# A change to a kernel

A Trainium2 kernel in raw Bass. Each change is traced through the code before it is run; then its result is given, and at the end why.

## The inputs

From the reference program:

~~~python
D_MODEL = 1024
BATCH = 1
SEQ = 512
DEPTH = 1
DEC_BATCH = 8
DEC_SEQ = 4
PAST_LEN = 256
PAGE_SIZE = 128
GDN_HEADS = 8
GDN_HEAD_DIM = 64
GDN_WIDTH = GDN_HEADS * GDN_HEAD_DIM
CONV_WIDTH = 4
CONV_DIM = 3 * GDN_WIDTH
GDN_CHUNK = 64
FOX_HEADS = 8
FOX_HEAD_DIM = 64
FOX_WIDTH = FOX_HEADS * FOX_HEAD_DIM
Q_BLOCK = 128
N_EXPERTS = 64
N_GROUPS = 8
TOPK_GROUPS = 4
TOP_K = 8
EXPERT_FF = 256
SHARED_FF = 256
ROUTED_SCALE = 2.5
DEEPNORM_ALPHA = (2.0 * DEPTH) ** 0.25
DEEPNORM_BETA = (8.0 * DEPTH) ** -0.25
LN_EPS = 1e-5
RMS_EPS = 1e-6
IN_SIZES = (CONV_DIM, GDN_WIDTH, GDN_HEADS, GDN_HEADS, FOX_WIDTH, FOX_WIDTH, FOX_WIDTH, FOX_HEADS, D_MODEL, D_MODEL)
N_IN = sum(IN_SIZES)
kernel_name = 'hybrid_gdn_fox_moe_deepnorm_adaln_step'
~~~

The reference program's inputs, by name, type and shape:

~~~text
x_prompt: float32 [1, 512, 1024]
x_sample: float32 [8, 4, 1024]
c_prompt: float32 [1, 1024]
c_sample: float32 [8, 1024]
cache_k: float32 [1, 20, 128, 8, 64]
cache_v: float32 [1, 20, 128, 8, 64]
cache_logf: float32 [1, 20, 128, 8]
state_ssm: float32 [1, 8, 8, 64, 64]
state_conv: float32 [1, 8, 3, 1536]
page_table: int32 [8, 2]
w_ada: float32 [1, 1024, 6144]
b_ada: float32 [1, 6144]
w_in: float32 [1, 1024, 5656]
conv_w: float32 [1, 4, 1536]
gdn_a_log: float32 [1, 8]
gdn_dt_bias: float32 [1, 8]
gdn_norm_g: float32 [1, 64]
fox_f_bias: float32 [1, 8]
w_branch_a: float32 [1, 512, 1024]
w_branch_b: float32 [1, 512, 1024]
w_out: float32 [1, 1024, 1024]
ln1_g: float32 [1, 1024]
ln1_b: float32 [1, 1024]
w_router: float32 [1, 1024, 64]
router_bias: float32 [1, 64]
w_gate: float32 [1, 64, 1024, 256]
w_up: float32 [1, 64, 1024, 256]
w_down: float32 [1, 64, 256, 1024]
ws_gate: float32 [1, 1024, 256]
ws_up: float32 [1, 1024, 256]
ws_down: float32 [1, 256, 1024]
ln2_g: float32 [1, 1024]
ln2_b: float32 [1, 1024]
~~~

## The kernel

This version passes the check below. Parts that the changes do not touch are left out, as marked.

~~~python
import numpy as np
import concourse.bass as bass
from concourse import mybir
F32 = mybir.dt.float32
I32 = mybir.dt.int32
U32 = mybir.dt.uint32
ALU = mybir.AluOpType
ACT = mybir.ActivationFunctionType
AX = mybir.AxisListType
P = 128
D = 1024
KD = D // P
# ... lines 13 to 16 left out
NT = PT + 1
# ... lines 18 to 32 left out
QUAD = 32
# ... lines 34 to 39 left out
HEAVY, THREE, WIDE, PAIRED, SMALL = 8, 20, 32, 40, 50
FIXED, NPAIR = (0, 1), 5
NF, LISTED = len(FIXED), PAIRED + NPAIR
# ... lines 43 to 46 left out
RX, RY = 4, 4
UNITS, LOADS = [], []
def segments(size, *loads_rows):
    owner = [load for load, rows in loads_rows for _ in range(rows // size)]
    return [(slice(size * i, size * i + size), load) for i, load in enumerate(owner)]
# ... lines 52 to 67 left out
for i in range(NF):
    LOADS.append(None)
    UNITS.append((LISTED + i, segments(P, (i, P))))
for kind in spread(dict(X=8, W=12, T=12, N=NPAIR), 3, 0):
# ... lines 72 to 82 left out
    elif kind == "T":
        r = next(three)
        LOADS += [r, SMALL + r - THREE]
        UNITS.append((r, segments(QUAD, (n, 96), (n + 1, QUAD))))
# ... lines 87 to 90 left out
NU = len(UNITS)
LAST_UNIT = {load: u for u, (_, parts) in enumerate(UNITS) for _, load in parts}
class Tick:
    live = []
    def __init__(self, nc, name):
        self.sem, self.n = nc.alloc_semaphore(name), 0
        Tick.live.append(self)
    def inc(self, ins, by=1):
        ins.then_inc(self.sem, by)
        self.n += by
        return self.n
# ... lines 102 to 105 left out
def build(nc, A, O):
    Tick.live.clear()
    sb = nc.alloc_sbuf_tensor("arena", [P, 53200], F32)
    bank = [nc.alloc_psum_tensor(f"bank{i}", [P, 512], F32) for i in range(8)]
# ... lines 110 to 150 left out
    selP, selS, sel9 = const(P), const(NS_TOK), const(QUAD)
# ... lines 152 to 161 left out
    x16_at = c + KD * QUAD
    cT, w24 = const(KD, QUAD), const(KD, 24)
# ... lines 164 to 180 left out
    for i, name in enumerate(("ga", "gb", "ga", "gb")):
# ... lines 182 to 231 left out
    def mod_product(pe, i, out):
        w = arrived(pe, i)
        for k in range(KD):
            q = slice(QUAD * (k % 4), QUAD * (k % 4) + QUAD)
            mm = nc.tensor.matmul(out[q, :], cT[:, k, :], w[:, k, :], start=k < 4, stop=k >= 4)
        return mm
    with nc.Block() as block:
        @block.gpsimd
        def _(pool):
# ... lines 241 to 249 left out
            fill(sel9, (0.0, 1.0), *((ne, -QUAD * j, 1, [[-1, QUAD]]) for j in range(4)))
            fill(selP, (0.0, 1.0), *((ne, -QUAD * j, 1, [[0, P]]) for j in range(4)))
            fill(selS.rearrange("p (b t) -> p b t", b=DB), (0.0, 1.0), *((ne, -QUAD * j - 1, 1, [[-1, DB], [0, DS]]) for j in range(4)))
# ... lines 253 to 282 left out
        def _(act):
# ... lines 284 to 289 left out
            for t in range(NT):
                n = TOKS[t]
                for half in range(2):
                    act.wait_ge(xT_mm.sem, 2 * t + half + 1)
                    src = bank[4 + (2 * t + half) % 4][:, 0:4 * n].rearrange("p (k n) -> p k n", k=4)
                    xT_sb.inc(nc.scalar.copy(hT[:, 4 * half:4 * half + 4, t * P:t * P + n], src))
# ... lines 296 to 388 left out
    QUARTERS = [(slice(QUAD * q, QUAD * q + QUAD), slice(P * q, P * q + P)) for q in range(4)]
# ... lines 390 to 402 left out
    with nc.Block() as block:
# ... lines 404 to 469 left out
        def _(act):
# ... lines 471 to 475 left out
            def take_values(t):
                act.wait_ge(fv_mm.sem, t + 1)
                for rows, cols in QUARTERS if t == PT else [(slice(0, P), slice(0, W))]:
                    ins = nc.scalar.copy(v_tm[0:TOKS[t], t, cols], bank[t][rows, 0:cols.stop - cols.start])
# ... lines 480 to 606 left out
    def conv_in(act, m, half):
        run, seqs = windows(pre[m % 2])
        src = filled(act, ("in", m, half))
        if half == 0:
            if m >= 2:
                act.wait_ge(conv_sum.sem, m - 1)
            read(("in", m, 0), nc.scalar.copy(run[:, CONV - 1:CONV - 1 + HALF], src[:, 0:HALF]))
            return
        step = chained(act, ach)
        step(nc.scalar.copy(run[:, CONV - 1 + HALF:PRE], src[:, 0:SEQ - HALF]))
        step(nc.scalar.copy(seqs[:, :, 0:CONV - 1], histT[:, m, 0:NH].rearrange("p (b i) -> p b i", b=DB)))
        read(("in", m, 1), nc.scalar.copy(seqs[:, :, CONV - 1:], src[:, SEQ - HALF:HALF].rearrange("p (b t) -> p b t", b=DB)))
# ... lines 619 to 656 left out
    def load_pages(sp, b):
        for g in range(NPG):
            page = sp.value_load(A["page_table"][b:b + 1, g:g + 1], min_val=0, max_val=NPHYS - 1)
            for i, name in enumerate(("cache_k", "cache_v")):
# ... lines 661 to 663 left out
    with nc.Block() as block:
        @block.tensor
        def _(pe):
# ... lines 667 to 699 left out
            for j, (t, h) in enumerate(JOBS):
# ... lines 701 to 742 left out
        def _(dve):
# ... lines 744 to 760 left out
            for j, (t, h) in enumerate(JOBS):
# ... lines 762 to 775 left out
        def _(act):
            def take_oT(t):
                src = filled(act, ("oT", t))
                read(("oT", t), nc.scalar.copy(oTb[:, :, t * P:(t + 1) * P], src.ap().rearrange("p (c n) -> p c n", c=CW)))
# ... lines 780 to 789 left out
            read("history", nc.scalar.copy(histT, src[:, 0:CT * (NH + CONV)].rearrange("p (m n) -> p m n", m=CT)))
# ... lines 791 to 793 left out
            for j, (t, h) in enumerate(JOBS):
# ... lines 795 to 800 left out
                pT_sb.inc(nc.scalar.copy(probT[j % 2][:, 0:t + 1, :].rearrange("p s n -> p (s n)"), bank[2 + j % 2][:, 0:n]))
# ... lines 802 to 838 left out
    with nc.Block() as block:
# ... lines 840 to 927 left out
        def _(act):
            def take(b):
# ... lines 930 to 932 left out
                for i in range(2):
                    ins = nc.scalar.copy(kT[b % 2][:, 2 * i:2 * i + 2, :], bank[i].ap().rearrange("p (c n) -> p c n", c=2))
# ... lines 935 to 956 left out
            st_sb.inc(nc.scalar.copy(oTb[:, :, SEQ:TOK], bank[4][:, 384:512].rearrange("p (c n) -> p c n", c=CW)))
# ... lines 958 to 1017 left out
    mod_d = nc.dram_tensor("later_modulation", (QUAD, 4 * D), F32).ap()
# ... lines 1019 to 1036 left out
    GROUP_OF = {p: i for i, p in enumerate(GROUPS)}
    ends, next_piece = {}, [0]
    slab_end = [None] * len(LATER)
    def later_piece(pe, p):
# ... lines 1041 to 1059 left out
        if kind == "raw":
            for k in range(KD):
                q = slice(QUAD * (k % 4), QUAD * (k % 4) + QUAD)
# ... lines 1063 to 1077 left out
    def later_out(act, place):
        while fill_rd.n < ends[place]:
# ... lines 1080 to 1083 left out
            if p[0] == "raw":
                if p[1]:
                    act.wait_ge(fill_mm.sem, GROUP_OF[("rows", p[1] - 1)] + 1)
                fill_rd.inc(nc.scalar.copy(raw, src.ap()))
            elif p[0] == "rows":
# ... lines 1089 to 1091 left out
                fill_rd.inc(nc.scalar.copy(mrow, src[:, 0:P]))
# ... lines 1093 to 1095 left out
            else:
# ... lines 1097 to 1100 left out
                fill_rd.inc(nc.scalar.copy(stage[j % 2][:, half * HALF:(half + 1) * HALF], src[:, 0:HALF]))
# ... lines 1102 to 1104 left out
    with nc.Block() as block:
# ... lines 1106 to 1144 left out
        def _(act):
            step = chained(act, ach)
            step(nc.scalar.copy(ab[:, :, 0], beta[0:NS_TOK, PT, :]))
# ... lines 1148 to 1150 left out
            for i in range(3):
                cn_sb.inc(nc.scalar.copy(cnew_rows[:, 512 * i:512 * i + 512], bank[3 + i][0:n, :]))
            later_out(act, "squares")
            act.wait_ge(g_sb.sem, 1)
            step(nc.scalar.copy(nF_odd[:, 0:SEQ], bank[1][0:H, :]))
# ... lines 1156 to 1185 left out
    S = at(T2 + 6656, CW, HD)
# ... lines 1187 to 1211 left out
    with nc.Block() as block:
        @block.tensor
        def _(pe):
# ... lines 1215 to 1217 left out
            def keys_and_decays(t):
# ... lines 1219 to 1221 left out
                for i, s in enumerate(srcs):
# ... lines 1223 to 1279 left out
            def weighted_rows(t):
# ... lines 1281 to 1287 left out
                for h in range(H):
                    for ch, c in enumerate(CHUNKS):
# ... lines 1290 to 1422 left out
        def _(act):
            def keys_and_decays(t):
# ... lines 1425 to 1428 left out
                for i in range(4):
                    dst = gqT_of[t % 2] if i == 3 else trT[:, i]
                    tr_sb.inc(nc.scalar.copy(dst, bank[i].ap().rearrange("p (c n) -> p c n", c=CW)))
# ... lines 1432 to 1441 left out
                xp_made.inc(nc.scalar.copy(xp, i16))
                for b in range(4):
                    rows, cols = slice(32 * b, 32 * b + 16), slice(32 * (b % 2) + 16, 32 * (b % 2) + 32)
                    ach.inc(nc.scalar.copy(Lm_of[0][rows, :, cols], LT[rows, :, cols]))
                for b in range(2):
                    rows, cols = slice(64 * b, 64 * b + 32), slice(32, 64)
                    ins = nc.scalar.copy(Lm_of[1][rows, :, cols], LT[rows, :, cols])
# ... lines 1449 to 1452 left out
            def scales_to_psum(t):
                ach.inc(nc.scalar.copy(by_psum[:, 0:2], gs[:, 1:3, t, :]))
                by_in.inc(nc.scalar.copy(by_psum[:, 2], beta[:, t, :]))
            def take_T(t):
                for hb in range(2):
                    act.wait_ge(t_mm.sem, 2 * t + hb + 1)
                    t_sb.inc(nc.scalar.copy(Tm[:, 4 * hb:4 * hb + 4, :], bank[hb][:, 0:256].rearrange("p (h n) -> p h n", h=4)))
            def take_P1(t, l):
                k = 2 * (NL * t + l)
                for hb in range(2):
                    act.wait_ge(p1_mm.sem, k + hb + 1)
                    p1_sb.inc(nc.scalar.copy(P1[:, 4 * hb:4 * hb + 4, :], bank[hb][:, 0:256].rearrange("p (h n) -> p h n", h=4)))
            later_out(act, "state before")
            keys_and_decays(0)
            for t in range(PT):
# ... lines 1468 to 1479 left out
                for ch, c in enumerate(CHUNKS):
# ... lines 1481 to 1604 left out
    with nc.Block() as block:
# ... lines 1606 to 1639 left out
        def _(act):
            act.wait_ge(ro_sum.sem, 1)
            ro_root.inc(nc.scalar.activation(ro, ro, ACT.Sqrt))
            for t in range(NT):
                n = TOKS[t]
                act.wait_ge(onT_mm.sem, t + 1)
                onT_sb.inc(nc.scalar.copy(oTa[:, :, t * P:t * P + n], bank[t % 2][:, 0:CW * n].rearrange("p (c n) -> p c n", c=CW)))
# ... lines 1647 to 1706 left out
    with nc.Block() as block:
        @block.tensor
        def _(pe):
            pe.wait_ge(branch_in[0].sem, 16)
            for m in range(KD):
                for w, tick, free, rhs, b0 in ((wba, ya_mm, ta_done, oTa, 0), (wbb, yb_mm, tb_done, oTb, 4)):
# ... lines 1713 to 1715 left out
                    if m >= 2:
                        pe.wait_ge(free.sem, m - 1)
                    tick.inc(feature_major(w, m, rhs, bank[b:b + 2], CW))
        @block.gpsimd
        def _(pool):
# ... lines 1721 to 1733 left out
            step(pool.affine_select(out=c4, in_=c4, compare_op=ALU.is_ge, fill=0.0, base=-1, pattern=[[0, 4], [1, QUAD]], channel_multiplier=-1))
            step(pool.iota(sort_id, pattern=[[1, 1]], base=0, channel_multiplier=1, **fl))
            step(pool.iota(sort_id[0:NF], pattern=[[1, 1]], base=int(LAST), channel_multiplier=1, **fl))
            for rows, cap in ((E, float(P)), (E - NF, 32.0), (SMALL, 64.0), (WIDE, 96.0), (THREE, 128.0), (HEAVY, 192.0)):
# ... lines 1738 to 1763 left out
        def _(dve):
# ... lines 1765 to 1778 left out
            def sample_token_values():
                dve.wait_ge(gch.sem, gch.n)
                for q in range(1, 4):
                    rows = tokval[QUAD * q:QUAD * q + QUAD, PT, :]
                    tokval_made.inc(nc.vector.tensor_scalar(rows, rows, float(2 * q - QUAD * TOPK * q), None, ALU.add))
            for m in range(KD - 1):
                dve.wait_ge(sg_done.sem, m + 1)
                for i, (y, out, b0, tick) in enumerate(((ya_mm, ta, 0, ta_done), (yb_mm, tb, 4, tb_done))):
# ... lines 1787 to 1802 left out
    TWO = [(slice(64 * i, 64 * i + QUAD), slice(256 * i, 256 * i + 256)) for i in range(2)]
# ... lines 1804 to 1810 left out
    wo_mm, wo_read, var_done, root_done, x1_done = (Tick(nc, n) for n in (
        "out_projection", "out_projection_read", "variance_done", "deviation_done", "x1_done"))
# ... lines 1813 to 1820 left out
    def load_expert(sp, n, e, gu, dn):
        both = gate_up_slot(n)
        for name, dst, tick in (("w_gate", both[:, 0], gu), ("w_up", both[:, 1], gu), ("w_down", down_slot(n), dn)):
            if name == "w_gate" and n >= RG:
                sp.wait_ge(gu_mm.sem, LAST_UNIT[n - RG] + 1)
            if name == "w_down" and n >= RD:
                sp.wait_ge(d_mm.sem, LAST_UNIT[n - RD] + 1)
# ... lines 1828 to 1839 left out
        step(nc.vector.tensor_copy(from_rows, floor_f))
        return nc.vector.tensor_copy(to_rows, slots_f)
    ranked = at(X0 + 12800, LC, p=E)
    twice, quad = at(X0 + 13568, 2, 64, p=E), at(X0 + 13696, 4, QUAD, p=E)
    units_f, floor_f = at(T2, NU), at(T2 + NU, NU)
    to_rows, from_rows = at(T2 + 2 * NU, NU, dt=U32), at(T2 + 3 * NU, NU, dt=U32)
    Xg = [at(X0 + 6144 + D * i, D) for i in range(3)] + [at(X0 + 5120, D)]
    XT = [at(X0 + 11520 + D * i, KD, P) for i in range(2)]
    Yb = [at(X0 + 13568, D), at(X0 + 14592, D), at(WS0, D), at(WS0 + D, D)]
    hid = [at(WS0 + 2 * D + FF * i, FF) for i in range(2)]
    hidT = [at(WS0 + 2 * D + 512 + FF * i, 2, P) for i in range(2)]
    lng2, lnb2 = at(WS0 + 3 * D, D), at(WS0 + 4 * D, D)
    ov_f, ov_floor = at(T2 + 4 * NU, 1), at(T2 + 4 * NU + 1, 1)
    ov_to, ov_from = at(T2 + 4 * NU + 2, 1, dt=U32), at(T2 + 4 * NU + 3, 1, dt=U32)
    BESIDE = {2: 0, 3: 1, 4: 2, 5: 3, 8: 4}
    sd_low, s_low = Tick(nc, "shared_down_low"), Tick(nc, "shared_folded_low")
    NPE = 6
    Y_OF = [u % 2 if u < max(BESIDE) + 3 else u % RY for u in range(NU)]
    y_turn = lambda u: 16 * Y_OF[:u].count(Y_OF[u])
    halves = lambda off: (at(off, 4, D), at(off + 4 * D, 4, D))
    rows8 = [halves(8 * D * i) for i in range(3)] + [(at(X0 + 5120, 4, D), at(X0 + 11520, 4, D))]
    acc = [at(T2, D), at(T2 + D, D)]
    diag = [at(d0 + 512 + P * i, P) for i in range(2 * NPE)]
    st2 = [at(d0 + 512 + 2 * P * NPE + 16 * i, 16) for i in range(2)]
    TAIL = [PT, 0, 1, 2, 3]
    first_hot = [[at(T1 + 1024 + P * (NF * t + i), P) if t < PT else at(T2 + 1024 + P * i, P) for i in range(NF)] for t in range(NT)]
    places, place_in = at(T2 + 1280, P), at(T2 + 1408, NT, NF)
    first_val = [at(T2 + 1408 + NF * NT + NT * i, NT) for i in range(NF)]
    assert T2 + 1408 + 2 * NF * NT <= WS0 and NF * PT * P <= 1024
    row_buffer = lambda u: Yb[u] if u < NF else Xg[(u - NF) % RX]
    rows_s = at(T2 + 2 * D, 2, D)
    assert T2 + 4 * D <= WS0 + 3 * D
    assert DN_SLOT[4] + 2048 <= T2 and T2 + 2 * D <= WS0 + 3 * D and max(GU_SLOT) + SLOT <= X0
    gl = [Tick(nc, f"gate_up_loaded{i}") for i in range(RG)]
    dl = [Tick(nc, f"down_loaded{i}") for i in range(RD)]
    sel_done, pos_mm, pos_rd, addr_done = (Tick(nc, n) for n in ("choice_done", "positions", "positions_read", "addresses_done"))
    tot_done, cnt_mm, hot_done, sort_mm, over_done, cum_mm, row_done, tab_mm, tab_done, order_done = (Tick(nc, n) for n in (
        "totals_done", "counts", "rank_one_hot", "sorted_experts", "overflow_units", "overflow_sums", "overflow_rows", "table_product",
        "table_done", "order_done"))
    su_mm, s_silu, s_hid, sT_mm, sT_sb, sd_mm, s_fold, gates_done = (Tick(nc, n) for n in (
        "shared_up", "shared_silu", "shared_hidden", "shared_hiddenT_in_psum", "shared_hiddenT_copied", "shared_down", "shared_folded",
        "gates_done"))
    scat, tab_out, ord_out, lists_in = (Tick(nc, n) for n in ("entries_scattered", "table_stored", "order_stored", "lists_gathered"))
    dup_done, unit_mm, unit_done = (Tick(nc, n) for n in ("lists_doubled", "unit_rows_in_psum", "unit_rows_done"))
    places_made, first_made, first_mm, first_done = (Tick(nc, n) for n in ("places_made", "first_one_hots", "first_rows_in_psum", "first_rows_done"))
# ... lines 1885 to 1892 stand in the diff
        "late_weights", "late_rows", "late_tokens", "late_scattered", "late_turn", "late_pool_turn"))
    ov_c1, ov_c2, ov_c3, ov_c4, ov_idx = (Tick(nc, n) for n in ("late_floor", "late_rounded_up", "late_rounded", "late_from", "late_rows_ready"))
    ov_xt, ov_xa, ov_xv, ov_gu, ov_s, ov_h, ov_ht, ov_hs, ov_d, ov_ya, ov_yv = (Tick(nc, n) for n in (
        "late_xT_in_psum", "late_xT_low", "late_xT_high", "late_gate_up", "late_silu", "late_hidden", "late_hiddenT_in_psum",
        "late_hiddenT", "late_down", "late_y_low", "late_y_high"))
    after_late = {n: Tick(nc, f"late_units_passed_{n}") for n in ("sp", "pe", "act", "dve", "pool")}
    y_ld = [[Tick(nc, f"expert_rows_loaded{t}_{h}") for h in range(2)] for t in range(NT)]
    diag_done, sum_mm, sum_rd, var2, root2, y_done = (Tick(nc, n) for n in (
        "gate_diagonals", "rows_summed", "sum_read", "variance2_done", "deviation2_done", "y_done"))
    def gather_rows(into, rows):
        return nc.gpsimd.indirect_dma_start(out=into, out_offset=None, in_=h2_d, in_offset=bass.IndirectOffsetOnAxis(ap=rows, axis=0),
                                            bounds_check=TOK - 1, oob_is_err=False)
    def scatter_rows(rows, of):
        return nc.gpsimd.indirect_dma_start(out=y_d, out_offset=bass.IndirectOffsetOnAxis(ap=rows, axis=0), in_=of, in_offset=None,
                                            bounds_check=TOK * TOPK - 1, oob_is_err=False)
    def transpose_rows(half, of):
        for k in range(4):
            kk = 4 * half + k
            mm = nc.tensor.transpose(bank[half][:, k * P:(k + 1) * P], of[:, kk * P:(kk + 1) * P], ident)
        return mm
    def gate_up(out, x, parts):
        for k in range(KD):
            for rows, n in parts:
                mm = nc.tensor.matmul(out[rows].rearrange("p (a n) -> p a n", a=2), x[:, k, rows], gate_up_slot(n)[:, :, k, :],
                                      start=k == 0, stop=k == KD - 1)
        return mm
    def down_half(out, half, h, parts):
        for k in range(2):
            for rows, n in parts:
                mm = nc.tensor.matmul(out[rows, :], h[:, k, rows], down_slot(n)[:, k, 512 * half:512 * half + 512], start=k == 0, stop=k == 1)
        return mm
    one = [(slice(0, P), 0)]
    def late_units(eng, name, unit):
        eng.wait_ge(tab_out.sem, 32)
        n = eng.value_load(count_d, min_val=0, max_val=OVER)
        with eng.If(n > 0):
            with eng.Fori(0, OVER) as i:
                with eng.If(n > i):
                    unit(i)
            eng.sem_inc(after_late[name].sem, 1)
        eng.sem_inc(after_late[name].sem, 1)
    with nc.Block() as block:
        @block.sync
        def _(sp):
            def load_shared(dst, name):
# ... lines 1938 to 1945 left out
            for n, e in enumerate(FIXED):
# ... lines 1947 to 1962 left out
            for t in TAIL:
                n = TOKS[t]
                if t == PT:
                    src = y_d[SEQ * TOPK:TOK * TOPK, :].rearrange("(i q c) d -> q i (c d)", q=4, c=2)
                    for q in range(4):
                        y_ld[t][0].inc(sp.dma_start(rows_s[QUAD * q:QUAD * q + QUAD].rearrange("p c d -> p (c d)"), src[q]), 16)
# ... lines 1969 to 1972 left out
            for i, t in enumerate(TAIL):
# ... lines 1974 to 1978 left out
        def _(pe):
# ... lines 1980 to 2055 left out
            def first_rows():
                pe.wait_ge(first_made.sem, NT)
                for i in range(NF):
# ... lines 2059 to 2070 left out
                    if depth[0]:
                        wo_mm.inc(mm)
            out_rows(1, 0, 1)
            for t in range(PT - 1):
                h2_transposes(t)
                out_rows(t + 2, 0)
                logits(t)
                out_rows(t + 2, 1)
                if t < 2:
                    place(t)
            h2_transposes(3)
            up(0, 0, 1)
            place(2)
            logits(3)
            up(0, 1, KD)
            h2_transposes(4)
            up(1, 0, 1)
            logits(4)
            up(1, 1, 3)
            place(3)
            up(1, 3, 6)
            place(4)
            up(1, 6, KD)
            counts()
            up(2, 0, 2)
            sort()
            up(2, 2, KD)
            overflow_sums()
            first_rows()
            up(3)
            table()
            up(4)
            def shared_step(kind, t):
                n = TOKS[t]
                if kind == "hiddenT":
                    pe.wait_ge(s_fold.sem, t) if t else pe.wait_ge(unit_done.sem, 1)
                    for k in range(2):
                        mm = nc.tensor.transpose(bank[7][:, k * n:(k + 1) * n], shS[t][0:n].rearrange("p (f k) -> p k f", k=2)[:, k, :], ident[0:n, 0:n])
                    sT_mm.inc(mm)
                    return
                half = 0 if kind == "low" else 1
                if half:
                    pe.wait_ge(s_low.sem, t + 1)
                else:
                    pe.wait_ge(sT_sb.sem, t + 1)
                    pe.wait_ge(shw.sem, 48)
# ... lines 2117 to 2134 stand in the diff
                if u >= 2:
                    pe.wait_ge(a_done.sem, u - 1)
                gate_up(bank[2 + u % 2], XT[u % 2], parts).then_inc(gu_mm.sem, 1)
            def hiddenT(u):
                pe.wait_ge(a_done.sem, u + 1)
                if u:
                    pe.wait_ge(at_sb2.sem, u)
                for k in range(2):
                    mm = nc.tensor.transpose(bank[4][:, k * P:(k + 1) * P], hid[u % 2].rearrange("p (f k) -> p k f", k=2)[:, k, :], ident)
                mm.then_inc(at_mm.sem, 1)
            def down_of(u):
                parts = UNITS[u][1]
                pe.wait_ge(at_sb2.sem, u + 1)
                for _, n in parts:
                    pe.wait_ge(dl[n % RD].sem, 16 * (n // RD + 1))
                for half, free in enumerate((y_a, y_v)):
                    if u:
                        pe.wait_ge(free.sem, u)
# ... lines 2153 to 2159 stand in the diff
                    hiddenT(u - 1)
                if u - 1 in BESIDE:
                    shared_step("high", BESIDE[u - 1])
                gate_up_of(u)
# ... lines 2164 to 2176 stand in the diff
            hiddenT(NU - 1)
            down_of(NU - 1)
            pe.wait_ge(y_a.sem, NU)
            pe.wait_ge(y_v.sem, NU)
            def late(i):
                pe.wait_ge(ov_g.sem, i * 16 + 16)
                transpose_rows(0, Xg[0])
                transpose_rows(1, Xg[0]).then_inc(ov_xt.sem, 1)
                pe.wait_ge(ov_xa.sem, i + 1)
                pe.wait_ge(ov_xv.sem, i + 1)
                pe.wait_ge(ov_w.sem, i * 48 + 48)
                gate_up(bank[2], XT[0], one).then_inc(ov_gu.sem, 1)
                pe.wait_ge(ov_h.sem, i + 1)
                for k in range(2):
                    mm = nc.tensor.transpose(bank[4][:, k * P:(k + 1) * P], hid[0].rearrange("p (f k) -> p k f", k=2)[:, k, :], ident)
                mm.then_inc(ov_ht.sem, 1)
                pe.wait_ge(ov_hs.sem, i + 1)
                for half in range(2):
                    mm = down_half(bank[5 + half], half, hidT[0], one)
                mm.then_inc(ov_d.sem, 1)
            late_units(pe, "pe", late)
            for i, t in enumerate(TAIL):
                n = TOKS[t]
                pe.wait_ge(diag_done.sem, 8 + NPE * i)
                if t == PT:
                    pe.wait_ge(y_ld[t][0].sem, 64)
                    for c in range(2):
                        for half in range(2):
                            mm = nc.tensor.matmul(bank[half][0:n, :], diag[c][:, 0:n], rows_s[:, c, 512 * half:512 * half + 512],
                                                  start=c == 0, stop=c == 1)
                    sum_mm.inc(mm)
                    continue
                if i >= 2:
                    pe.wait_ge(sum_rd.sem, i - 1)
                for k in range(NPE):
                    if k % 4 == 0:
                        pe.wait_ge(y_ld[t][k // 4].sem, 16)
                    for half in range(2):
                        mm = nc.tensor.matmul(bank[2 * (i % 2) + half][0:n, :], diag[NPE * (i % 2) + k][0:n, 0:n],
                                              rows8[t][k // 4][0:n, k % 4, 512 * half:512 * half + 512], start=k == 0, stop=k == NPE - 1)
                sum_mm.inc(mm)
        @block.scalar
        def _(act):
            load_mod(act, gtb, 0, gtb_load)
            act.wait_ge(mT_last.sem, 1)
# ... lines 2222 to 2229 left out
                root_done.inc(nc.scalar.activation(v, v, ACT.Sqrt))
            def take_h2T(t):
                n = TOKS[t]
                for half in range(2):
                    act.wait_ge(h2T_mm.sem, 2 * t + half + 1)
                    src = bank[2 + half][:, 0:4 * n].rearrange("p (k n) -> p k n", k=4)
                    if t == PT:
                        h2T_sb.inc(nc.scalar.copy(hT_s[:, 4 * half:4 * half + 4, :].rearrange("p k (q n) -> p k q n", q=4),
                                                  src.unsqueeze(2).to_broadcast([P, 4, 4, n])))
                        continue
                    h2T_sb.inc(nc.scalar.copy(hT[:, 4 * half:4 * half + 4, t * P:t * P + n], src))
            def scores(t):
                act.wait_ge(lg_mm.sem, t + 1)
                sig_done.inc(nc.scalar.activation(sig[:, t, :], bank[LG_BANK[t]][:, 0:E], ACT.Sigmoid))
            def shared_silu(t):
                n = TOKS[t]
                act.wait_ge(su_mm.sem, t + 1)
                s_silu.inc(nc.scalar.activation(shS[t][0:n], bank[UP_BANK[t]][0:n, 0:FF], ACT.Silu))
            def shared_hiddenT(t):
                n = TOKS[t]
                act.wait_ge(sT_mm.sem, t + 1)
                if t:
                    act.wait_ge(sd_mm.sem, t)
                sT_sb.inc(nc.scalar.copy(shT[:, :, 0:n], bank[7][:, 0:2 * n].rearrange("p (k n) -> p k n", k=2)))
            def store_table():
                act.wait_ge(tab_done.sem, 2)
                tab_out.inc(act.dma_start(over_d, tab_i), 16)
                tab_out.inc(act.dma_start(count_d, count_i[0:1]), 16)
            deviation(0)
            deviation(1)
            take_h2T(0)
            scores(0)
            deviation(2)
            take_h2T(1)
            scores(1)
            take_h2T(2)
            deviation(3)
            scores(2)
            take_h2T(3)
            scores(3)
            deviation(4)
            take_h2T(4)
            scores(4)
            shared_silu(0)
            shared_silu(1)
# ... lines 2275 to 2285 stand in the diff
                    act.wait_ge(at_mm.sem, u - 1)
                nc.scalar.activation(hid[u % 2], bank[2 + u % 2][:, 0:FF], ACT.Silu).then_inc(silu_d.sem, 1)
            def y_low(u):
                act.wait_ge(d_mm.sem, u + 1)
# ... lines 2290 to 2307 stand in the diff
                    l2_load.inc(act.dma_start(lng2, A["ln2_g"].broadcast_to([P, D])), 16)
                    l2_load.inc(act.dma_start(lnb2, A["ln2_b"].broadcast_to([P, D])), 16)
            y_low(NU - 1)
            def late(i):
                act.wait_ge(ov_xt.sem, i + 1)
                nc.scalar.copy(XT[0][:, 0:4, :], bank[0].ap().rearrange("p (k n) -> p k n", k=4)).then_inc(ov_xa.sem, 1)
                act.wait_ge(ov_gu.sem, i + 1)
                nc.scalar.activation(hid[0], bank[2][:, 0:FF], ACT.Silu).then_inc(ov_s.sem, 1)
                act.wait_ge(ov_d.sem, i + 1)
                nc.scalar.copy(Yb[0][:, 0:512], bank[5][:, :]).then_inc(ov_ya.sem, 1)
            late_units(act, "act", late)
            def diagonals(i):
                if i >= 2:
                    act.wait_ge(sum_mm.sem, i - 1)
                if TAIL[i] == PT:
                    for c in range(2):
                        for q in range(4):
                            rows = slice(QUAD * q, QUAD * q + QUAD)
                            diag_done.inc(nc.scalar.mul(diag[c][rows, 0:QUAD], ident[rows, rows], gates[rows, PT, 2 * q + c:2 * q + c + 1]))
                    return
                for k in range(NPE):
                    diag_done.inc(nc.scalar.mul(diag[NPE * (i % 2) + k], ident, gates[:, TAIL[i], k:k + 1]))
            def root(i):
                act.wait_ge(var2.sem, i + 1)
                v = st2[i % 2][0:TOKS[TAIL[i]], 13:14]
                root2.inc(nc.scalar.activation(v, v, ACT.Sqrt))
            act.wait_ge(all_rows.sem, 1)
            act.wait_ge(gates_done.sem, 1)
            diagonals(0)
            diagonals(1)
            for i in range(NT):
                root(i)
                if i + 2 < NT:
                    diagonals(i + 2)
        @block.gpsimd
        def _(pool):
            def enter(t, k):
                scat.inc(nc.gpsimd.indirect_dma_start(out=list_rows, out_offset=bass.IndirectOffsetOnAxis(ap=adi[:, t, k:k + 1], axis=0),
                                                      in_=tokval[:, t, k:k + 1], in_offset=None), 16)
            pool.wait_ge(side_store.sem, 16)
            for t in range(NT):
                pool.wait_ge(addr_done.sem, t + 1)
                for k in range(TOPK if t < PT else 2):
                    enter(t, k)
                if t == 0:
                    pool.wait_ge(wo_mm.sem, 2 * NT)
                    fl = dict(allow_small_or_imprecise_dtypes=True)
                    places_made.inc(pool.iota(places, pattern=[[1, P]], base=0, channel_multiplier=0, **fl))
                    for i in range(NF):
                        places_made.inc(pool.iota(first_val[i], pattern=[[P * TOPK, NT]], base=TOPK - 1 - FILL, channel_multiplier=TOPK, **fl))
            pool.wait_ge(h2_store.sem, 16 * NT)
            pool.wait_ge(first_done.sem, 1)
            for u in range(NF):
                gather_rows(row_buffer(u), from_rows[:, LISTED + u:LISTED + u + 1]).then_inc(first_ld[u].sem, 16)
            pool.wait_ge(order_done.sem, 2)
            pool.wait_ge(x1_done.sem, NT)
            pool.wait_ge(scat.sem, scat.n)
            lists_in.inc(nc.gpsimd.indirect_dma_start(out=ranked, out_offset=None, in_=list_d,
# ... lines 2366 to 2372 stand in the diff
                pool.wait_ge(y_a.sem, u + 1)
                pool.wait_ge(y_v.sem, u + 1)
                col = UNITS[u][0]
                scatter_rows(to_rows[:, col:col + 1], Yb[Y_OF[u]]).then_inc(y_out[Y_OF[u]].sem, 16)
            pool.wait_ge(unit_done.sem, 1)
            pool.wait_ge(su_mm.sem, PT)
            for u in range(NF, NF + RX):
                gather(u)
            for u in range(1, NU):
                if u + NF + RX - 1 < NU:
                    gather(u + NF + RX - 1)
                scatter(u - 1)
            scatter(NU - 1)
            for j in range(RY):
                pool.wait_ge(y_out[j].sem, 16 * Y_OF.count(j))
            def late(i):
                pool.wait_ge(ov_idx.sem, i + 1)
                pool.sem_inc(pool_turn.sem, 1)
                gather_rows(Xg[0], ov_from).then_inc(ov_g.sem, 16)
                pool.wait_ge(ov_ya.sem, i + 1)
                pool.wait_ge(ov_yv.sem, i + 1)
                pool.sem_inc(pool_turn.sem, 1)
                scatter_rows(ov_to, Yb[0]).then_inc(ov_out.sem, 16)
                pool.wait_ge(ov_out.sem, i * 16 + 16)
                pool.sem_inc(ov_turn.sem, 1)
            pool.sem_inc(ov_turn.sem, 1)
            late_units(pool, "pool", late)
            pool.sem_inc(all_rows.sem, 1)
        @block.vector
        def _(dve):
            step = chained(dve, vch)
            TT, TS, STT = nc.vector.tensor_tensor, nc.vector.tensor_scalar, nc.vector.scalar_tensor_tensor
            def add_gate_bias(load, gate, bias):
                dve.wait_ge(load.sem, 16 * (DS + 2))
                for i, m in enumerate((P, NS_TOK)):
                    done(gt_ready, TT(gate[0:m, i], gate[0:m, i], bias[0:m], ALU.add))
            def layernorm(t):
                n = TOKS[t]
                r, x = res[0:n], x_tm[0:n, t, :]
                if t == 0:
                    dve.wait_ge(x_back.sem, 32)
                    add_gate_bias(gtb_load, gtb, b_gt)
                for half in range(2):
                    dve.wait_ge(wo_mm.sem, 2 * t + half + 1)
                    for rows, part in TWO if t == PT else [(slice(0, P), slice(0, 512))]:
                        cols = slice(512 * half + part.start, 512 * half + part.stop)
# ... lines 2419 to 2435 left out
            def residual(t):
# ... lines 2437 to 2441 left out
                done(x1_done, TT(x, x, lnb[0:n], ALU.add))
# ... lines 2443 to 2465 left out
            def address(t):
# ... lines 2467 to 2474 left out
                else:
                    for q in range(4):
                        rows = slice(QUAD * q, QUAD * q + QUAD)
# ... lines 2478 to 2488 left out
            def rank_experts():
                ids, e = iotaE[0:E], iotap[0:E]
                step(STT(keyf, base[0:E], float(E), ids, ALU.mult, ALU.subtract))
                step(TS(keyf[:, 0:NF], keyf[:, 0:NF], -LAST, None, ALU.add))
# ... lines 2493 to 2542 left out
            def copy_lists():
                dve.wait_ge(lists_in.sem, 16)
                step(nc.vector.tensor_copy(quad, ranked[:, 0:QUAD].unsqueeze(1).to_broadcast([E, 4, QUAD])))
# ... lines 2546 to 2557 left out
            def first_one_hots(t):
                n = TOKS[t]
                if t == 0:
                    dve.wait_ge(places_made.sem, 1 + NF)
                step(TT(place_in[0:n, t, :], key[0:n, t, 0:NF], ebase[0:n, 0:NF], ALU.subtract))
                step(TT(first_val[1][0:n, t:t + 1], first_val[1][0:n, t:t + 1], selm[0:n, t, 0:1], ALU.subtract))
                for i in range(NF):
                    ins = TS(first_hot[t][i][0:n], places[0:n], place_in[0:n, t, i:i + 1], None, ALU.is_equal)
                    done(first_made, ins) if i == NF - 1 else step(ins)
            def first_indices():
                dve.wait_ge(first_mm.sem, 1)
                cols = slice(LISTED, NU)
                step(TS(units_f[:, cols], bank[4][:, 256:256 + NF], float(FILL), None, ALU.add))
                done(first_done, row_indices(step, *(v[:, cols] for v in (units_f, floor_f, to_rows, from_rows))))
            for out, b, g in ((ta, 2, sg[(KD - 1) % NG][:, 0, :]), (tb, 6, sg[(KD - 1) % NG][:, 1, :])):
                step(TT(out[:, 0:HALF], bank[b][:, 0:HALF], g[:, 0:HALF], ALU.mult))
                step(TT(out[:, HALF:TOK], bank[b + 1][:, 0:HALF], g[:, HALF:TOK], ALU.mult))
            done(mT_last, TT(mT[:, KD - 1, :], ta, tb, ALU.add))
            layernorm(0)
            residual(0)
            layernorm(1)
            residual(1)
            add_gate_bias(gt2_load, gt2b, b_gt2)
            choose(0)
            layernorm(2)
            residual(2)
            address(0)
            choose(1)
            layernorm(3)
            address(1)
            choose(2)
            address(2)
            layernorm(4)
            first_one_hots(0)
            first_one_hots(1)
            first_one_hots(2)
            choose(3)
            choose(4)
            address(3)
            address(4)
            totals()
            rank_experts()
            order_and_excess()
            first_one_hots(3)
            first_one_hots(4)
            shared_hidden(0)
            shared_hidden(1)
            first_indices()
            residual(3)
            residual(4)
            shared_hidden(2)
            overflow_rows()
            shared_hidden(3)
            def fold_beside(half, t):
                n = TOKS[t]
                dve.wait_ge(sd_mm.sem, t + 1) if half else dve.wait_ge(sd_low.sem, t + 1)
                cols = slice(512 * half, 512 * half + 512)
                x = x_tm[0:n, t, cols]
# ... lines 2616 to 2626 stand in the diff
                nc.vector.tensor_tensor(h, h, bank[2 + u % 2][:, FF:2 * FF], ALU.mult).then_inc(a_done.sem, 1)
            def hiddenT(u):
                dve.wait_ge(at_mm.sem, u + 1)
                if u >= 2:
                    dve.wait_ge(d_mm.sem, u - 1)
                nc.vector.tensor_copy(hidT[u % 2], bank[4][:, 0:2 * P].rearrange("p (k n) -> p k n", k=2)).then_inc(at_sb2.sem, 1)
            def y_high(u):
                dve.wait_ge(d_mm.sem, u + 1)
# ... lines 2635 to 2658 stand in the diff
                    gate_sums()
                if 10 <= u < 10 + NT:
                    gate_values(u - 10)
            hiddenT(NU - 1)
            y_high(NU - 1)
            def late(i):
                dve.wait_ge(ov_l.sem, i * 16 + 16)
                nc.vector.tensor_scalar(ov_floor, ov_f, 1.0 / TOPK, -0.4375, ALU.mult, ALU.add).then_inc(ov_c1.sem, 1)
                dve.wait_ge(ov_c1.sem, i + 1)
                nc.vector.tensor_scalar(ov_floor, ov_floor, 8388608.0, None, ALU.add).then_inc(ov_c2.sem, 1)
                dve.wait_ge(ov_c2.sem, i + 1)
                nc.vector.tensor_scalar(ov_floor, ov_floor, 8388608.0, None, ALU.subtract).then_inc(ov_c3.sem, 1)
                dve.wait_ge(ov_c3.sem, i + 1)
                nc.vector.tensor_copy(ov_from, ov_floor).then_inc(ov_c4.sem, 1)
                dve.wait_ge(ov_c4.sem, i + 1)
                nc.vector.tensor_copy(ov_to, ov_f).then_inc(ov_idx.sem, 1)
                dve.wait_ge(ov_xt.sem, i + 1)
                nc.vector.tensor_copy(XT[0][:, 4:8, :], bank[1].ap().rearrange("p (k n) -> p k n", k=4)).then_inc(ov_xv.sem, 1)
                dve.wait_ge(ov_s.sem, i + 1)
                nc.vector.tensor_tensor(hid[0], hid[0], bank[2][:, FF:2 * FF], ALU.mult).then_inc(ov_h.sem, 1)
                dve.wait_ge(ov_ht.sem, i + 1)
                nc.vector.tensor_copy(hidT[0], bank[4][:, 0:2 * P].rearrange("p (k n) -> p k n", k=2)).then_inc(ov_hs.sem, 1)
                dve.wait_ge(ov_d.sem, i + 1)
                nc.vector.tensor_copy(Yb[0][:, 512:D], bank[6][:, :]).then_inc(ov_yv.sem, 1)
            late_units(dve, "dve", late)
            dve.wait_ge(l2_load.sem, 32)
            for i, t in enumerate(TAIL):
                n = TOKS[t]
                a, st = acc[i % 2][0:n], st2[i % 2][0:n]
                gate = lambda k: gates[0:n, t, k:k + 1]
                dve.wait_ge(sum_mm.sem, i + 1)
                if t < PT:
                    dve.wait_ge(y_ld[t][1].sem, 16)
                for half in range(2):
                    cols = slice(512 * half, 512 * half + 512)
                    if t == PT:
                        ins = TT(a[:, cols], bank[2 * (i % 2) + half][0:n, :], gt2b[0:n, 1, cols], ALU.mult)
                        done(sum_rd, ins) if half else step(ins)
                        continue
                    ins = STT(a[:, cols], rows8[t][1][0:n, 3, cols], gate(7), bank[2 * (i % 2) + half][0:n, :], ALU.mult, ALU.add)
                    done(sum_rd, ins) if half else step(ins)
                if t < PT:
                    step(STT(a, rows8[t][1][0:n, 2, :], gate(6), a, ALU.mult, ALU.add))
                    step(TT(a, a, gt2b[0:n, 0, :], ALU.mult))
                step(TT(a, a, x_tm[0:n, t, :], ALU.add))
                for j in range(2):
# ... lines 2705 to 2733 left out
~~~

## The check

Each version is built for the chip and then run in the instruction-level simulator with its race detector on. The run must end, and the outputs must be finite and agree with the reference within bounds. A version can fail by a data race, a semaphore race, a deadlock, NaN or inf, wrong values, a read of memory that it has not written, or a refusal by the build. The simulator fills memory that was never written with NaN and refuses most reads of bytes that still belong to an earlier tile.

## Change 1, to the kernel above

~~~diff
--- before.py
+++ after.py
@@ -1885,8 +1885,8 @@
     first_ld = [Tick(nc, f"first_tokens_gathered{i}") for i in range(NF)]
     g_ld = [Tick(nc, f"tokens_gathered{i}") for i in range(RX)]
     y_out = [Tick(nc, f"rows_scattered{i}") for i in range(RY)]
-    xt_mm, xt_a, xt_v, gu_mm, silu_d, a_done, at_mm, at_sb2, d_mm, y_a, y_v = (Tick(nc, n) for n in (
-        "xT_in_psum", "xT_copied_low", "xT_copied_high", "gate_up_product", "silu_done", "hidden_done", "hiddenT_in_psum",
+    xt_v, gu_mm, silu_d, a_done, at_mm, at_sb2, d_mm, y_a, y_v = (Tick(nc, n) for n in (
+        "xT_made", "gate_up_product", "silu_done", "hidden_done", "hiddenT_in_psum",
         "hiddenT_copied", "down_product", "y_copied_low", "y_copied_high"))
     l2_load, all_rows = Tick(nc, "ln2_loaded"), Tick(nc, "all_rows_written")
     ov_w, ov_l, ov_g, ov_out, ov_turn, pool_turn = (Tick(nc, n) for n in (
@@ -2117,18 +2117,8 @@
                 for k in range(2):
                     mm = nc.tensor.matmul(bank[7][0:n, :], shT[:, k, 0:n], ws[1][:, k, 512 * half:512 * half + 512], start=k == 0, stop=k == 1)
                 sd_mm.inc(mm) if half else sd_low.inc(mm)
-            def xT(u):
-                if u < NF:
-                    pe.wait_ge(first_ld[u].sem, 16)
-                else:
-                    pe.wait_ge(g_ld[(u - NF) % RX].sem, 16 * ((u - NF) // RX + 1))
-                for half, free in enumerate((xt_a, xt_v)):
-                    if u:
-                        pe.wait_ge(free.sem, u)
-                    transpose_rows(half, row_buffer(u)).then_inc(xt_mm.sem, 1)
             def gate_up_of(u):
                 parts = UNITS[u][1]
-                pe.wait_ge(xt_a.sem, u + 1)
                 pe.wait_ge(xt_v.sem, u + 1)
                 for _, n in parts:
                     pe.wait_ge(gl[n % RG].sem, 32 * (n // RG + 1))
@@ -2153,7 +2143,6 @@
                     mm = down_half(bank[5 + half], half, hidT[u % 2], parts)
                 mm.then_inc(d_mm.sem, 1)
             pe.wait_ge(s_hid.sem, 3)
-            xT(0)
             pe.wait_ge(h2T_sb.sem, 2 * NT)
             for u in range(NU):
                 if u:
@@ -2164,13 +2153,9 @@
                 if u == 0:
                     unit_rows()
                     pe.wait_ge(s_hid.sem, NT)
-                if u == 1:
-                    down_of(0)
-                if u + 1 < NU:
-                    xT(u + 1)
                 if u in BESIDE:
                     shared_step("hiddenT", BESIDE[u])
-                if u >= 2:
+                if u:
                     down_of(u - 1)
                 if u in BESIDE:
                     shared_step("low", BESIDE[u])
@@ -2275,11 +2260,6 @@
             shared_silu(2)
             shared_silu(3)
             shared_silu(4)
-            def xT_low(u):
-                act.wait_ge(xt_mm.sem, 2 * u + 1)
-                if u >= 2:
-                    act.wait_ge(gu_mm.sem, u - 1)
-                nc.scalar.copy(XT[u % 2][:, 0:4, :], bank[0].ap().rearrange("p (k n) -> p k n", k=4)).then_inc(xt_a.sem, 1)
             def silu(u):
                 act.wait_ge(gu_mm.sem, u + 1)
                 if u >= 2:
@@ -2290,18 +2270,12 @@
                 if y_turn(u):
                     act.wait_ge(y_out[Y_OF[u]].sem, y_turn(u))
                 nc.scalar.copy(Yb[Y_OF[u]][:, 0:512], bank[5][:, :]).then_inc(y_a.sem, 1)
-            act.wait_ge(x1_done.sem, NT)
-            xT_low(0)
             store_table()
             for u in range(NU):
                 silu(u)
-                if u == 1:
-                    y_low(0)
-                if u + 1 < NU:
-                    xT_low(u + 1)
                 if u in BESIDE:
                     shared_hiddenT(BESIDE[u])
-                if u >= 2:
+                if u:
                     y_low(u - 1)
                 if u == max(BESIDE) + 2:
                     act.wait_ge(s_fold.sem, NT)
@@ -2366,7 +2340,7 @@
                                                       in_offset=bass.IndirectOffsetOnAxis(ap=order_i.bitcast(U32), axis=0)), 16)
             def gather(u):
                 if u >= NF + RX:
-                    pool.wait_ge(xt_mm.sem, 2 * (u - RX) + 2)
+                    pool.wait_ge(xt_v.sem, u - RX + 1)
                 col = UNITS[u][0]
                 gather_rows(row_buffer(u), from_rows[:, col:col + 1]).then_inc(g_ld[(u - NF) % RX].sem, 16)
             def scatter(u):
@@ -2616,11 +2590,19 @@
                 step(TT(shD[0:n], bank[7][0:n, :], gt2b[0:n, t // PT, cols], ALU.mult))
                 ins = STT(x, x, ALPHA, shD[0:n], ALU.mult, ALU.add)
                 done(s_fold, ins) if half else done(s_low, ins)
-            def xT_high(u):
-                dve.wait_ge(xt_mm.sem, 2 * u + 2)
+            def xT(u):
+                if u < NF:
+                    dve.wait_ge(first_ld[u].sem, 16)
+                else:
+                    dve.wait_ge(g_ld[(u - NF) % RX].sem, 16 * ((u - NF) // RX + 1))
                 if u >= 2:
                     dve.wait_ge(gu_mm.sem, u - 1)
-                nc.vector.tensor_copy(XT[u % 2][:, 4:8, :], bank[1].ap().rearrange("p (k n) -> p k n", k=4)).then_inc(xt_v.sem, 1)
+                for a in range(4):
+                    slots = slice(QUAD * a, QUAD * a + QUAD)
+                    by_quarter = row_buffer(u)[slots].rearrange("p (k q j) -> p q k j", k=KD, q=4)
+                    for q in range(4):
+                        ins = nc.vector.transpose(XT[u % 2][QUAD * q:QUAD * q + QUAD, :, slots], by_quarter[:, q])
+                ins.then_inc(xt_v.sem, 1)
             def hidden(u):
                 dve.wait_ge(silu_d.sem, u + 1)
                 h = hid[u % 2]
@@ -2635,24 +2617,25 @@
                 if y_turn(u):
                     dve.wait_ge(y_out[Y_OF[u]].sem, y_turn(u))
                 nc.vector.tensor_copy(Yb[Y_OF[u]][:, 512:D], bank[6][:, :]).then_inc(y_v.sem, 1)
-            xT_high(0)
             shared_hidden(4)
             overflow_table()
+            xT(0)
             copy_lists()
             for u in range(NU):
                 if u:
                     hiddenT(u - 1)
                 if u - 1 in BESIDE:
                     fold_beside(1, BESIDE[u - 1])
+                if u >= 2 and u + 1 < NU:
+                    xT(u + 1)
                 hidden(u)
                 if u == 0:
                     unit_indices()
+                    xT(1)
+                if u:
+                    y_high(u - 1)
                 if u == 1:
-                    y_high(0)
-                if u + 1 < NU:
-                    xT_high(u + 1)
-                if u >= 2:
-                    y_high(u - 1)
+                    xT(2)
                 if u in BESIDE:
                     fold_beside(0, BESIDE[u])
                 if u == 6:
~~~

### Trace

1. Hunks in order.
 (a) Ticks `xt_mm` and `xt_a` go; `xt_v` stays, renamed "xT_made".
 (b) PE loses `xT`, with its waits on `first_ld`, `g_ld`, `xt_a`, `xt_v` and its writes to banks 0 and 1; `gate_up_of` waits only on `xt_v`.
 (c) PE start: `xT(0)` goes.
 (d) PE loop: `down_of(u - 1)` for every u ≥ 1.
 (e), (f) ACT loses `xT_low` and the wait on `x1_done`; `y_low(u - 1)` for u ≥ 1.
 (g) Pool `gather` waits on `xt_v` at `u - RX + 1`.
 (h) DVE gets `xT`: sixteen `nc.vector.transpose` per unit, from `row_buffer(u)` into `XT[u % 2]`.
 (i) DVE order: `xT(0)` after `overflow_table`, `xT(1)` after `unit_indices`, `xT(2)` after `y_high(0)`, the others before `hidden(u)`.

2. Indexing of `xT`. `row_buffer(u)[slots]` is [32, 1024], viewed as "p (k q j) -> p q k j" with k=8, q=4 and so j=32. `by_quarter[:, q]` is [32, 8, 32], element (p,k,j) = row 32a+p, column 128k+32q+j. The destination is partitions 32q..32q+31, all k, columns 32a..32a+31: also [32, 8, 32]. Block by block this gives `XT[32q+j, k, 32a+p]` = row 32a+p, column 128k+32q+j. The old `transpose_rows` put column kk·128+d on partition d, slot kk. With d=32q+j these are the same. Over a, q = 0..3 all 128×128 positions of each k are written.

3. Is the operand legal? The Trainium skill's Vector engine page says the DVE transpose works on independent 32×32 blocks, SBUF to SBUF. Both sides have 32 partitions starting on a quadrant, and eight runs of 32. Both are SBUF fp32. The page does not say how a 3-D pattern is walked or which element sizes are taken; eight consecutive blocks of 32 is the only reading that matches the shapes. The two-input hang needs two SBUF tensor inputs in one instruction; a transpose has one, so it is no A. This stays a residual risk, not a fault.

4. Increment: `ins.then_inc(xt_v.sem, 1)` sits on the last of sixteen. VectorE is a strict FIFO, and the next op does not start before the pipe drains, so the last completion covers the other fifteen. Each trip adds 1: unit u done means `xt_v` = u+1, as `gate_up_of` expects. Only DVE increments it.

5. Coverage: u=0 issues `xT(1)`, u=1 `xT(2)`, u=2 `xT(3)` through `u >= 2 and u + 1 < NU`; u=NU-2 issues `xT(NU-1)`, and u=NU-1 none. Every unit once, in order.

6. First trips, for a cycle. `xT(0)` waits on `first_ld[0]`; Pool issues it after `h2_store` and `first_done`, and `first_indices` is earlier on DVE. `shared_hidden(4)` and `overflow_table` need PE's `up(4)` and `table()`, both before `gate_up_of(0)`. PE takes gate_up(0) at `xt_v` 1, then `unit_rows`; `copy_lists` follows `xT(0)` and waits for `lists_in`, whose Pool waits do not involve the unit loop. ACT's `silu(0)` frees `hidden(0)`; `unit_indices`, then `xT(1)` on `first_ld[1]`. At u=1: `hiddenT(0)` needs PE's hiddenT(0), gated by `a_done` 1; gate_up(1) by `xt_v` 2. `y_high(0)` needs down_of(0), which needs `at_sb2` 1. `xT(2)` needs `g_ld[0]` 16, and Pool reaches gather(2) after `unit_done`. No circle.

7. Trips u=2 and 3. DVE `hiddenT(1)`, `xT(3)` on `g_ld[1]` and `gu_mm` 2, `hidden(2)`, `y_high(1)` on `d_mm` 2, then `fold_beside(0, 0)` on `sd_low`. PE in u=2: hiddenT(1), gate_up(2), shared hiddenT, down_of(1), shared low. At u=3 PE's shared high waits on `s_low` 1, already given by DVE, and DVE's `fold_beside(1, 0)` precedes `xT(4)`, which waits on `gu_mm` 3. That product was issued in u=2. It closes.

8. Pool in a middle trip u: gather(u+5) waits for `xt_v` u+2, that is `xT(u+1)`, issued in DVE trip u. Then scatter(u-1) waits for `y_v` u, later in the same trip. `y_high(v)`, in DVE trip v+1, at the latest waits on a scatter of an earlier unit of that slot, v-2 with two slots: Pool trip v-1, behind gather(v+4), needing `xT(v)` of DVE trip v-1. Earlier, so no cycle. `xT(u+1)` needs gather(u+1) of Pool trip u-4. The reuse is also right: gather(6) overwrites `Xg[0]`, read by `xT(2)`, and waits `xt_v` 3.

9. `XT` reuse: `xT(u)` overwrites unit u-2's tile; `gu_mm` ≥ u-1 says gate_up(u-2) is complete.

10. Overlaps. `XT[1]` spans X0+12544..13568 and contains `ranked` at X0+12800. `xT(1)` follows `unit_indices`, so `copy_lists` and the PE product are past. `XT[0]` ends at 12544 and misses `ranked`.
 `Yb[0]`, unit 0's rows, begins at 13568 where `twice` and `quad` lie. `copy_lists` writes `quad` after `xT(0)` with no wait on `xt_v`. Does that destroy rows still being read? Both run on DVE in program order, and the later op does not start before the pipe has consumed its inputs; the page's stale case is read after write, not this. It closes as write after read.
 `overflow_table` now precedes the read of `Yb[0]`; its destinations are left out.

11. Removed `x1_done` wait on ACT: it guarded ACT's write to `XT[0]`. DVE now writes it, after `residual(4)` in its own order. Old readers on PE and ACT are past, because `shared_hidden(4)` needs the last `up` and silu. `first_ld[0]` follows `h2_store`. `silu(0)` is behind `gu_mm` 1, thus `xt_v` 1.

12. Removed bank 0 and 1 traffic: the next shown writers of those banks are `late` and the tail sums, behind PE's `y_a` and `y_v` at NU. `Yb[1]`: `y_low(1)` waits on `d_mm` 2, behind gate_up(1) and `xt_v` 2. No printed line still names `xt_mm` or `xt_a`; `late` uses its own `ov_xa`.

13. Weighing. Values, counts, buffer reuse and wait order hold. The riskiest new access is DVE's read of `Yb[0]` next to `copy_lists`, closed by DVE's program order with `xT(0)` before `copy_lists()`. What remains is the unseen scratch of `overflow_table` and the build's treatment of the fp32 3-D transpose. The forecast is a pass.

Verdict before the run: it passes the check (chance of passing: 80 in 100).

### Result

The version failed with a data race.

~~~text
RaceCondition: Single-core race (core 0)
WRITE(arena) without proper synchronization with prior op READ(arena) which is DVE instruction #939, but this WRITE is only synchronized with DVE instructions through #938.
Prior Instruction I-12446 : DVE StreamTranspose wait:S[first_tokens_gathered0]>=16 out=[dt.float32@arena_set+36096:[[53200, 32], [128, 8], [1, 32]]] in=[dt.float32@arena_set+38144:[[53200, 32], [128, 8], [1, 32]]] 
Current Instruction I-12463 : DVE TensorCopy wait:S[lists_gathered]>=16 out=[dt.float32@arena_set+38272:[[53200, 64], [1, 128]]] in=[dt.float32@arena_set+37376:[[53200, 64], [0, 4], [1, 32]]]  update:S[vector_step]++1
~~~

## Trying a fix

The current instruction is `copy_lists` writing `quad` at 38272 for 128 elements; the prior read, DVE #939, is the first transpose of `xT(0)`, which reads `Yb[0]` from 38144. That start is X0+13568, so X0 is 24576 and `quad`, at X0+13696, lies inside unit 0's rows. The write is ordered only through #938. `xT(0)` raises `xt_v` at its last transpose, but `copy_lists` waits only on `lists_in`. Step 10 saw the overlap and wrongly let program order close it. The added DVE reads before `copy_lists()` set it off. The repair must wait for `xt_v` 1 ahead of all writes in `copy_lists`, likely including `twice`. Calling `copy_lists` earlier would spoil gathered rows. Other buffer reuses reach `xt_v` through `gu_mm`, `d_mm` or Pool.

~~~diff
--- before.py
+++ after.py
@@ -2516,4 +2516,5 @@
                 done(gates_done, ins) if t == NT - 1 else step(ins)
             def copy_lists():
+                dve.wait_ge(xt_v.sem, 1)
                 dve.wait_ge(lists_in.sem, 16)
                 step(nc.vector.tensor_copy(quad, ranked[:, 0:QUAD].unsqueeze(1).to_broadcast([E, 4, QUAD])))
~~~

The last of the sixteen transposes raises `xt_v` to 1, and its completion covers the earlier ones on the same queue, so both list buffers are written after every read of `Yb[0]`. The increment precedes the wait on DVE, so no cycle arises, and `xT(1)` increments only after it. The remaining risk is a hidden overlap in left-out lines or the value order of the three-dimensional transpose; a pass is more likely. Chance of passing: 83 in 100.

The patched version passed the check.

The run confirms that a wait on `xt_v` at 1 ends the reported race, and that the check lets the last transpose's increment cover the fifteen before it; the patched version was not run on a chip. The patch supplies the order that the checker found missing and keeps the whole change; as far as the model of held instructions named below holds, a chip has that order already, and there the wait adds none. That `twice` is also written there remains a guess at left-out lines.

## Why change 1 failed

The message supplies the rule: program order on DVE does not count as synchronization for a write after a read, so the read's completion must be awaited. In the passing kernel PE read `Yb[0]`, and `xT_high(0)` waited for `xt_mm` at 2 before `copy_lists()`.

On a chip (not run) the Vector engine page's model of held instructions makes harm unlikely: the copy starts in quadrant 0, while the last transpose read and wrote quadrant 3, so the copy starts after all earlier Vector instructions finish. Only the checker objects, as far as that model holds.

The trace in hindsight. Step 10 found the exact pair and closed it wrongly: "Both run on DVE in program order, and the later op does not start before the pipe has consumed its inputs". It assumed that the checker accepts queue order for a write after read. The page it leaned on calls the drain a start-to-start gap and adds that a next op that is not held starts earlier, so the blanket statement, made in step 4 as well, is too wide; only the quadrant change supports order here, and step 10 never worked that out.

The printed code showed the gap: no printed DVE line of the failing version waits on `xt_v`. The removed `dve.wait_ge(xt_mm.sem, 2 * u + 2)` had ordered these bytes; step 11 listed what the removed `x1_done` wait guarded, step 12 followed the removed bank traffic, and both passed over this wait. Step 13 then offered the faulty access as closed. The waits recounted in steps 8 and 9 hold.

To carry over. When a read moves from another engine onto the Vector engine, which later overwrites the same bytes, look for a semaphore wait before the overwrite that covers that read's completion, directly or through another engine, because this race detector does not take DVE program order as one. List the removed wait that used to cover the old reader.
